# A change to a kernel

A Trainium2 kernel in raw Bass. Each change is traced through the code before it is run; then its result is given, and at the end why.

## The inputs

From the reference program:

~~~python
D_MODEL = 1024
BATCH = 1
SEQ = 1024
DEPTH = 1
DEC_BATCH = 8
DEC_SEQ = 1
PAST_LEN = 256
PAGE_SIZE = 128
N_HEADS = 8
HEAD_DIM = 64
V_DIM = 2 * HEAD_DIM
QK_WIDTH = N_HEADS * 2 * HEAD_DIM
ATTN_WIDTH = N_HEADS * V_DIM
ROPE_THETA = 10000.0
Q_BLOCK = 128
POOL_WINDOWS = (2, 4, 8, 16)
POOL_GROUPS = len(POOL_WINDOWS)
POOL_GROUP_DIM = 128
POOL_WIDTH = POOL_GROUPS * POOL_GROUP_DIM
POOL_OUT_DIM = D_MODEL // POOL_GROUPS
POOL_BUF = max(POOL_WINDOWS) - 1
N_BRANCHES = 2
IN_COLS = 2 * QK_WIDTH + ATTN_WIDTH + POOL_WIDTH + N_BRANCHES * D_MODEL
N_GROUPS = 4
EXPERTS_PER_GROUP = 4
N_EXPERTS = N_GROUPS * EXPERTS_PER_GROUP
TOP_K_IN_GROUP = 2
EXPERT_FF = D_MODEL // 4
LN_EPS = 1e-5
SUBLN_EPS = 1e-5
N_MOD = 6
kernel_name = "hybrid_pool_diffattn_hmoe_decode_step"
~~~

The reference program's inputs, by name, type and shape:

~~~text
x_prompt: float32 [1, 1024, 1024]
x_sample: float32 [8, 1, 1024]
cache_k: float32 [1, 20, 128, 8, 2, 64]
cache_v: float32 [1, 20, 128, 8, 128]
state_pool: float32 [1, 8, 15, 512]
page_table: int32 [8, 2]
c_prompt: float32 [1, 1024]
c_sample: float32 [8, 1024]
w_ada: float32 [1, 1024, 6144]
b_ada: float32 [1, 6144]
w_in: float32 [1, 1024, 5632]
lambda_q1: float32 [1, 64]
lambda_k1: float32 [1, 64]
lambda_q2: float32 [1, 64]
lambda_k2: float32 [1, 64]
subln_g: float32 [1, 128]
w_pool: float32 [1, 4, 128, 256]
pool_scale: float32 [1, 1024]
w_out: float32 [1, 1024, 1024]
ln1_g: float32 [1, 1024]
ln1_b: float32 [1, 1024]
w_group: float32 [1, 1024, 4]
b_group: float32 [1, 4]
w_router: float32 [1, 1024, 16]
b_router: float32 [1, 16]
w_e_gate: float32 [1, 16, 1024, 256]
w_e_up: float32 [1, 16, 1024, 256]
w_e_down: float32 [1, 16, 256, 1024]
ln2_g: float32 [1, 1024]
ln2_b: float32 [1, 1024]
~~~

## The kernel

This version passes the check below. Parts that the changes do not touch are left out, as marked.

~~~python
from contextlib import ExitStack
import numpy as np
import concourse.bass as bass
from concourse import mybir
F32 = mybir.dt.float32
F32R = mybir.dt.float32r
BF16 = mybir.dt.bfloat16
I32 = mybir.dt.int32
U32 = mybir.dt.uint32
ALU = mybir.AluOpType
ACT = mybir.ActivationFunctionType
AX = mybir.AxisListType
P = 128
D = 1024
KC = D // P
SEQ = 1024
NS = 8
T = SEQ + NS
PIECE = T // 3
NT = SEQ // P
# ... lines 21 to 35 left out
NMOD = 6
# ... lines 37 to 78 left out
    def __init__(self, sem, per, first=0):
        self.sem, self.per, self.first = sem, per, first
    def wait(self, eng, h, k):
        eng.wait_ge(self.sem, h * self.per + (self.first + k + 1))
    def wait_first(self, eng, k):
        eng.wait_ge(self.sem, k + 1)
class Chain:
    def __init__(self, eng, sem):
        self.eng, self.sem, self.base, self.n = eng, sem, 0, 0
# ... lines 88 to 91 left out
    def loop(self, start, end, per):
        chain = self
        class _Loop:
# ... lines 95 to 100 left out
            def __exit__(self, *a):
                r = self.cm.__exit__(*a)
                used = chain.n - self.before
                assert used == per or a[0], ("chained instructions in a turn", used)
# ... lines 105 to 110 left out
def _build(nc, ctx, I, O):
    def sb(name, shape, dt):
        return ctx.enter_context(nc.sbuf_tensor(name, shape, dt))
    def sem(name):
        return ctx.enter_context(nc.semaphore(name))
# ... lines 116 to 125 left out
    class Pool_:
        def __init__(self, t, size):
            self.t, self.size, self.at = t, size, 0
        def take(self, n, *dims):
            a = self.t[:, self.at:self.at + n]
            self.at += n
            assert self.at <= self.size, (self.at, self.size)
            if len(dims) == 2:
                a = a.rearrange("p (a b) -> p a b", a=dims[0])
            if len(dims) == 3:
                a = a.rearrange("p (a b c) -> p a b c", a=dims[0], b=dims[1])
            return a
# ... lines 138 to 141 left out
    S = ctx.enter_context(nc.psum_tensor("S", [P, 2048], F32))
    TB = [ctx.enter_context(nc.psum_tensor(f"T{i}", [P, 512], F32)) for i in range(2)]
    OB = ctx.enter_context(nc.psum_tensor("OB", [P, 512], F32))
    PB = ctx.enter_context(nc.psum_tensor("PB", [P, 512], F32))
    Sb = [S[:, 512 * i:512 * i + 512] for i in range(4)]
# ... lines 147 to 150 left out
    sublng = smp.take(1)
    pscale = smp.take(8)
    modT = smp.take(144, 16, 9)
# ... lines 154 to 168 left out
    pt = sb("pt", [1, 16], I32)
    mod_d = dram("mod_d", [9, NMOD * D])
# ... lines 171 to 176 left out
    x_p = I["x_prompt"].rearrange("b s d -> (b s) d")
    x_s = I["x_sample"].rearrange("b s d -> (b s) d")
    w_in = I["w_in"][0].rearrange("(k p) n -> p k n", p=P)
    w_ada = I["w_ada"][0].rearrange("(k p) n -> p k n", p=P)
# ... lines 181 to 186 left out
    ck = I["cache_k"][0].rearrange("n p h m d -> n p h (m d)")
    cv = I["cache_v"][0]
# ... lines 189 to 192 left out
    waits_apart = sem("waits_apart")
    def apart(eng):
        eng.sem_inc(waits_apart, 1)
    v_chain, a_chain, p_chain = sem("vector_chain"), sem("scalar_chain"), sem("gpsimd_chain")
    f = Pool_(F, NF)
# ... lines 198 to 212 stand in the diff
    r_heads = r.at
    ld_c = sem("ld_c")
    ld_ada = [sem(f"ld_ada{i}") for i in range(3)]
    ld_x = sem("ld_x")
    ld_small = sem("ld_small")
    ada_done = sem("ada_done")
    ada_row = sem("ada_row")
    ada_st = [sem(f"ada_st{i}") for i in range(3)]
    cT_done, silu_done, cT_copied = sem("cT_done"), sem("silu_done"), sem("cT_copied")
    modT_done, modT_copied = sem("modT_done"), sem("modT_copied")
# ... lines 223 to 228 left out
    ubuf = [f.take(16 + T) for _ in range(2)]
    sA = f.take(16 + SEQ)
    sB = f.take(16 + SEQ)
    pooled = f.take(T)
    poolo = [f.take(T) for _ in range(2)]
    stt = f.take(512)
# ... lines 235 to 242 stand in the diff
    plr = [r1.take(T) for _ in range(2)]
    wpr = [r1.take(256) for _ in range(2)]
    w_landed = [sem(f"w_landed{i}") for i in range(2)]
    w_hi = Event(sem("w_hi"), 5, 4)
    w_lo = Event(sem("w_lo"), 5, 4)
    piece_ready = Event(sem("piece_ready"), 15, 12)
    piece_copied = Event(sem("piece_copied"), 15, 12)
# ... lines 250 to 262 left out
    cosT, sinT = cossin[:, 0, :], cossin[:, 1, :]
# ... lines 264 to 272 left out
    wraw2 = [f.take(KC * P, KC, P) for _ in range(2)]
    wraw = wraw2
    assert f_pool <= f.at - 2 * KC * P
    swp = f.take(PIECE)
# ... lines 277 to 284 left out
    r2.at = r_heads
# ... lines 286 to 310 left out
    mt32 = [f.take(D, KC, P) for _ in range(2)]
# ... lines 312 to 315 left out
    h2T = f.take(D, KC, P)
    g1b, sc2b, sh2b, l1g, l1b = [f.take(D) for _ in range(5)]
    r3 = Pool_(R, NR)
    wo = [r3.take(KC * D, KC, D) for _ in range(2)]
    mhl = [[r3.take(D, KC, P) for _ in range(2)] for _ in range(2)]
    wrgv = f.take(KC * 20, KC, 20)
# ... lines 322 to 354 left out
    assert f.at <= 4096
# ... lines 356 to 359 left out
    raw_g = [f.take(KC * FF, KC, FF) for _ in range(2)]
    raw_u = [f.take(KC * FF, KC, FF) for _ in range(2)]
# ... lines 362 to 367 left out
    gu = [[r4.take(KC * 512, KC, 512) for _ in range(2)] for _ in range(2)]
    dn = [[r4.take(2 * D, 2, D) for _ in range(2)] for _ in range(2)]
    hg = [[r4.take(D, KC, P) for _ in range(2)] for _ in range(2)]
# ... lines 371 to 382 left out
    f = Pool_(F, NF)
    x5 = [f.take(D) for _ in range(2)]
    ya = [f.take(D) for _ in range(3)]
    yb = [f.take(D) for _ in range(3)]
# ... lines 387 to 394 stand in the diff
    tab5 = sem("tab5")
    out_ready = sem("out_ready")
    m5_used = sem("m5_used")
    def landed_value(h, c):
# ... lines 399 to 401 left out
    COLS = (QC, KCOL, VC, GPC, GAC)
    def piece_bank(n, first):
        return Sb[n % 4] if first else {9: Sb[3], 11: Sb[1], 12: Sb[0], 13: Sb[3]}.get(n, PB)
    block = ctx.enter_context(nc.Block())
    @block.sync
    def _(sp):
        with nc.allow_non_contiguous_dma(reason="small tables by feature"):
# ... lines 409 to 430 stand in the diff
                before = -1 if c == 0 else c - 2 if c > 1 else -2
                w_lo.wait(sp, h, before)
                w_hi.wait(sp, h, before)
                col = h * P + COLS[c]
                sp.dma_start(wraw2[c % 2], w_in[:, :, bass.ds(col, P)]).then_inc(w_landed[c % 2], 16)
            def wchunk(col, b, landed):
                sp.dma_start(wraw[b], w_in[:, :, bass.ds(col, P)]).then_inc(w_landed[b], 16)
            sp.dma_start(stt[0:120, :], I["state_pool"][0].rearrange("b r c -> (b r) c")).then_inc(ld_pool, 16)
            for g in range(4):
                if g >= 2:
                    w_hi.wait_first(sp, g - 2)
                    w_lo.wait_first(sp, g - 2)
# ... lines 443 to 451 stand in the diff
            sp.wait_ge(state_st, 16)
            stage_end(sp, 1)
            def pages(h, table, landed):
                apart(sp)
                for n in range(16):
                    page = sp.value_load(pt[0:1, n:n + 1], min_val=0, max_val=N_PHYS - 1)
# ... lines 458 to 484 left out
            wov = I["w_out"][0].rearrange("(k p) n -> p k n", p=P)
# ... lines 486 to 490 left out
            def tile3(t, b, rows, wait):
# ... lines 492 to 497 left out
                sp.dma_start(x3[b][0:rows, :], (x_p[bass.ds(t * P, rows), :] if rows == P else x_s)).then_inc(x3_landed[b], 16)
# ... lines 499 to 506 left out
            sp.dma_start(g1b, mod_d[0:1, 2 * D:3 * D].to_broadcast([P, D])).then_inc(tab_landed, 16)
            sp.dma_start(l1g, I["ln1_g"].to_broadcast([P, D])).then_inc(tab_landed, 16)
            sp.dma_start(l1b, I["ln1_b"].to_broadcast([P, D])).then_inc(tab_landed, 16)
            sp.dma_start(sh2b, mod_d[0:1, 3 * D:4 * D].to_broadcast([P, D])).then_inc(tab_landed, 16)
            sp.dma_start(sc2b, mod_d[0:1, 4 * D:5 * D].to_broadcast([P, D])).then_inc(tab_landed, 16)
            sp.dma_start(wrgv[:, :, 0:4], I["w_group"][0].rearrange("(k p) n -> p k n", p=P)).then_inc(tab_landed, 16)
            sp.dma_start(wrgv[:, :, 4:20], I["w_router"][0].rearrange("(k p) n -> p k n", p=P)).then_inc(tab_landed, 16)
            sp.dma_start(brg[:, 0:4], I["b_group"].to_broadcast([P, 4])).then_inc(tab_landed, 16)
            sp.dma_start(brg[:, 4:20], I["b_router"].to_broadcast([P, 16])).then_inc(tab_landed, 16)
# ... lines 516 to 521 left out
            sp.dma_start(g1b[0:NS, :], mod_d[1:9, 2 * D:3 * D]).then_inc(tab_landed, 16)
            sp.dma_start(sh2b[0:NS, :], mod_d[1:9, 3 * D:4 * D]).then_inc(tab_landed, 16)
            sp.dma_start(sc2b[0:NS, :], mod_d[1:9, 4 * D:5 * D]).then_inc(tab_landed, 16)
# ... lines 525 to 528 left out
            def experts(n, b, i):
                tile = i + b * HALF
                e = sp.value_load(te[0:1, bass.ds(tile, 1)], min_val=0, max_val=NE - 1)
                def gate_up():
                    sp.dma_start(raw_g[b], I["w_e_gate"][0, bass.ds(e, 1)].rearrange("a (k p) n -> p (a k) n", p=P)).then_inc(e_landed[b], 16)
                    sp.dma_start(raw_u[b], I["w_e_up"][0, bass.ds(e, 1)].rearrange("a (k p) n -> p (a k) n", p=P)).then_inc(e_landed[b], 16)
                def down():
                    sp.dma_start(raw_d[b], I["w_e_down"][0, bass.ds(e, 1)].rearrange("a (k p) n -> p (a k) n", p=P)).then_inc(d_landed[b], 16)
# ... lines 537 to 564 left out
            sp.dma_start(g2b, mod_d[0:1, 5 * D:6 * D].to_broadcast([P, D])).then_inc(tab5, 16)
            sp.dma_start(l2g, I["ln2_g"].to_broadcast([P, D])).then_inc(tab5, 16)
            sp.dma_start(l2b, I["ln2_b"].to_broadcast([P, D])).then_inc(tab5, 16)
            for t in range(NT + 1):
# ... lines 569 to 571 left out
                sp.dma_start(x5[t % 2][0:rows, :], x1_d[t * P:t * P + rows, :]).then_inc(x5_landed[t % 2], 16)
            sp.wait_ge(m5_used, NT)
            sp.dma_start(g2b[0:NS, :], mod_d[1:9, 5 * D:6 * D]).then_inc(tab5, 16)
            sp.wait_ge(out_st[0], ST5 + 16 * 5)
            sp.wait_ge(out_st[1], ST5 + 16 * 4)
    @block.tensor
    def _(pe):
        mm, tr = nc.tensor.matmul, nc.tensor.transpose
        def mm3(out, w, m, start=True, stop=True):
            mm(out, w[0], m[1], start=start, stop=False)
            mm(out, w[1], m[0], start=False, stop=False)
            return mm(out, w[0], m[0], start=False, stop=stop)
        pe.wait_ge(ld_c, 48)
        pe.wait_ge(silu_done, 1)
        for k in range(KC):
# ... lines 587 to 592 stand in the diff
                pe.wait_ge(modT_copied, n)
# ... lines 594 to 610 stand in the diff
                    pe.wait_ge(h_full, m - 1)
# ... lines 612 to 617 stand in the diff
        last.then_inc(xT_done, 1)
        stage_end(pe, 0)
        def piece(b, s, bank, low):
            x = [t[:, :, s * PIECE:(s + 1) * PIECE] for t in hT]
            for k in range(KC):
                mm(bank[:, 0:PIECE], whl[b][0][:, k, :], x[1][:, k, :], start=(k == 0), stop=False)
                mm(bank[:, 0:PIECE], whl[b][0][:, k, :], x[0][:, k, :], start=False, stop=False)
            low()
            for k in range(KC):
                last = mm(bank[:, 0:PIECE], whl[b][1][:, k, :], x[0][:, k, :], start=False, stop=(k == KC - 1))
            return last
        pe.wait_ge(ld_pool, 16)
        for g in range(4):
# ... lines 631 to 642 stand in the diff
                for s in range(3):
                    n = 6 * g + 3 * c + s
                    if n >= 2:
# ... lines 646 to 651 stand in the diff
                n = 3 * g + s
                if n >= 4:
# ... lines 654 to 661 stand in the diff
            if n % 3 == 0:
                w_hi.wait(pe, h, c)
            if first:
                piece_copied.wait(pe, h, n - 4)
            elif n in (11, 12):
                ln_done.wait(pe, h - 1, 12 - n)
            else:
                piece_copied.wait(pe, h, {9: 7, 10: 8, 13: 9, 14: 10}.get(n, n - 1))
            piece(c % 2, n % 3, piece_bank(n, first), lambda: w_lo.wait(pe, h, c) if n % 3 == 0 else None).then_inc(piece_ready.sem, 1)
        def kv_rows(h, n):
            if n == 0:
                piece_rope.wait(pe, h, 5)
                piece_copied.wait(pe, h, 8)
# ... lines 675 to 684 left out
        def scores(h, i):
            L = (i + 1) * P
            for m in range(2):
                for a in range(0, L, 512):
# ... lines 689 to 691 left out
                    mm(out, q[0], k[1], start=True, stop=False)
                    mm(out, q[1], k[0], start=False, stop=False)
                    if a + 512 >= L:
                        mm(S[:, m * SEQ + i * P:m * SEQ + L], identb[:, :], maskb[:, :], start=False, stop=False)
                    last = mm(out, q[0], k[0], start=False, stop=True)
            last.then_inc(s_ready.sem, 1)
        def groups(h, i, part):
            p = i // 2
            at = p * (p + 1) // 2
            def turn(g):
                n = at + g
# ... lines 703 to 717 left out
            def product(g):
                n = at + g
# ... lines 720 to 723 left out
                for j in range(2):
                    last = mm3(OB[:, 0:256], [v[:, 2 * g + j, :] for v in vhl], [w[:, j, :] for w in wt[n % 2]],
# ... lines 726 to 739 left out
        def step(h, nxt, first):
            qk_hi.wait(pe, h, 0)
            qk_lo.wait(pe, h, 0)
            if first:
                piece_copied.wait(pe, h, 14)
            else:
                ln_done.wait(pe, h, -1)
                piece_copied.wait(pe, h, 12)
# ... lines 748 to 750 left out
            for b in range(2):
                last = mm(TB[b][:, :], ones, Bd[:, 4 * b:4 * b + 4, :], start=True, stop=True)
            last.then_inc(qbc_ready.sem, 1)
            for i in range(8):
# ... lines 755 to 778 left out
                if i == 2:
# ... lines 780 to 782 left out
                    mm(TB[1][0:16, PAST:PAST + 1], sE[:, :, :], ones[:, 0:1], start=True, stop=True).then_inc(sT_ready.sem, 1)
                if i == 4:
# ... lines 785 to 789 left out
                    mm(TB[1][0:NS, 32:33], const("sel")[0:16, :], ps32[0:16, PAST:PAST + 1], start=True, stop=True)\
                        .then_inc(pnT_ready.sem, 1)
                if i == 6:
# ... lines 793 to 795 left out
                    for n in range(16):
                        mm(TB[0][0:NS, 0:P], W8[:, n, :], KV[:, n, :], start=(n == 0), stop=False)
                    mm(TB[0][0:NS, 0:P], dgw[0:NS, :], vso[0:NS, :], start=False, stop=True).then_inc(os_ready.sem, 1)
# ... lines 799 to 805 left out
            for s in range(3):
                mm(Sb[s][:, 0:PIECE], ones, sq[:, s * PIECE:(s + 1) * PIECE], start=True, stop=True).then_inc(ms_ready.sem, 1)
# ... lines 808 to 824 left out
        def project(n, b, rows, first=False):
# ... lines 826 to 829 left out
            for q in range(2):
                for k in range(KC):
# ... lines 832 to 834 left out
                    last = mm3(S[0:rows, 1024 * b + 512 * q:1024 * b + 512 * q + 512], [m[:, k, 0:rows] for m in mhl[b]],
                               [w[:, k, 512 * q:512 * q + 512] for w in wo], start=(k == 0), stop=(k == KC - 1))
            last.then_inc(wout_ready, 1)
        def turn_rows3(n, b, rows):
            pe.wait_ge(h2_done, n + 1)
            for k in range(KC):
                last = tr(TB[k // 4][:, (k % 4) * P:(k % 4) * P + rows], h2t[b][0:rows, k * P:(k + 1) * P], ident[0:rows, 0:rows])
            last.then_inc(h2T_ready, 1)
        def router(n, rows):
            pe.wait_ge(h2T_copied, n + 1)
            pe.wait_ge(rl_used, n + 1)
            for k in range(KC):
                last = mm(PB[0:rows, 0:20], h2T[:, k, 0:rows], wrgv[:, k, :], start=(k == 0), stop=(k == KC - 1))
# ... lines 848 to 870 left out
        mm(TB[0][:, 0:144], trib[:, :], Mb[:, :], start=True, stop=True)
        mm(TB[1][:, 0:144], onesb[:, :], Mb[:, :], start=True, stop=True).then_inc(pos_ready, 1)
        stage_end(pe, 3)
        def turn_rows(n, b, landed, later):
# ... lines 875 to 877 left out
            for k in range(KC):
# ... lines 879 to 882 left out
        def gate_up(n, b, later):
# ... lines 884 to 887 left out
            for q in range(2):
# ... lines 889 to 891 left out
                for k in range(4 * q, 4 * q + 4):
                    last = mm3(Sb[b], [x[:, k, :] for x in hg[b]], [w[:, k, :] for w in gu[b]], start=(k == 0), stop=(k == KC - 1))
            last.then_inc(gu_used, 1)
        def turn_act(n, later):
# ... lines 896 to 898 left out
            for c in range(2):
                last = tr(PB[:, c * P:(c + 1) * P], av[:, c * P:(c + 1) * P], ident)
            last.then_inc(avT_ready, 1)
        def down(n, b, later):
# ... lines 903 to 908 left out
            for q in range(2):
                for c in range(2):
                    last = mm3(Sb[2 + q], [a[:, c, :] for a in aT], [w[:, c, 512 * q:512 * q + 512] for w in dn[b]],
                               start=(c == 0), stop=(c == 1))
            last.then_inc(dn_used, 1)
        def tile4(n, b, landed, before, more=True):
# ... lines 915 to 933 left out
    def _(act):
# ... lines 935 to 938 left out
        def act_(out, in_, func=ACT.Copy, **kw):
            return nc.scalar.activation(out, in_, func, **kw)
        act.wait_ge(ld_c, 48)
        act_(crow[0:9, :], crow[0:9, :], ACT.Silu).then_inc(silu_done, 1)
# ... lines 943 to 961 stand in the diff
            if g >= 2:
                piece_ready.wait_first(act, 3 * (g - 2) + 2)
            act_(whl[g % 2][0], wraw[g % 2]).then_inc(w_hi.sem, 1)
        def pooling(g):
            act.wait_ge(uT_ready, g + 1)
            if g:
                act.wait_ge(u_st, 32 * g)
            act_(upo[0:BUF, :], OB[0:BUF, 0:P]).then_inc(uT_copied, 1)
            act_(uso[0:NS, :], OB[0:NS, P:2 * P]).then_inc(uT_copied, 1)
            act.wait_ge(uT_copied, 2 * g + 2)
            act.dma_start(O[4][0, 0, :, g * P:(g + 1) * P], upo[0:BUF, :]).then_inc(u_st, 16)
            act.dma_start(O[7][0, :, BUF - 1, g * P:(g + 1) * P], uso[0:NS, :]).then_inc(u_st, 16)
            act.wait_ge(wp_landed, 16)
            if g:
                act.wait_ge(pool_ready, 6 * g)
            act_(wpr[0], wp32[:, g, :]).then_inc(pl_hi, 1)
            act.wait_ge(pooled_done, g + 1)
            act_(plr[0], pooled).then_inc(pl_hi, 1)
            for c in range(2):
                ch = 2 * g + c
                if ch >= 2:
                    act.wait_ge(pool_st[c], 16 * g)
                for s in range(3):
                    n = 3 * ch + s
                    act.wait_ge(pool_ready, n + 1)
                    act_(poolo[c][:, s * PIECE:(s + 1) * PIECE], TB[n % 2][:, 0:PIECE], ACT.Copy, scale=pscale[:, ch:ch + 1])\
                        .then_inc(pool_out, 1)
                act.wait_ge(pool_out, 3 * ch + 3)
                act.dma_start(pool_d[ch], poolo[c]).then_inc(pool_st[c], 16)
        w_split(0)
        for g in range(4):
            if g < 3:
                w_split(g + 1)
            if g >= 2:
                act.wait_ge(pool_split, 2 * (g - 1))
                act.wait_ge(uT_ready, g - 1)
            for s in range(3):
                n = 3 * g + s
                piece_ready.wait_first(act, n)
                act_(ubuf[g % 2][:, 16 + s * PIECE:16 + (s + 1) * PIECE], Sb[n % 4][:, 0:PIECE]).then_inc(piece_copied.sem, 1)
            if g:
                pooling(g - 1)
        pooling(3)
        stage_end(act, 1)
        def split(h, c):
            act.wait_ge(w_landed[c % 2], landed_value(h, c))
            if c == 0:
                piece_ready.wait(act, h, -1)
            elif c == 1:
                piece_ready.wait(act, h, -4 if not isinstance(h, int) or h else -1)
            else:
                piece_ready.wait(act, h, 3 * (c - 2) + 2)
            sig(act_(whl[c % 2][0], wraw2[c % 2]), w_hi, h, c)
        def take(h, n, first=False):
            if not first:
                if n == 0:
                    qk_lo.wait(act, h, -1)
                if n == 3:
                    kt_ready.wait(act, h, -1)
            piece_ready.wait(act, h, n)
            bank = piece_bank(n, first)
            cols = slice((n % 3) * PIECE, (n % 3 + 1) * PIECE)
            if n < 6:
                dst = (q32, k32)[n // 3][:, cols]
                sig(act_(dst, bank[:, 0:PIECE]), piece_copied, h, n)
                if n:
                    piece_rope.wait(act, h, n - 1)
                for g, src in enumerate((1, 0, 3, 2)):
                    last = act_(swp[32 * g:32 * g + 32, :], dst[32 * src:32 * src + 32, :])
                sig(last, swap_done, h, n)
            elif n < 9:
                sig(act_(v32[:, cols], bank[:, 0:PIECE]), piece_copied, h, n)
            else:
                sig(act_(gate[(n - 9) // 3][:, cols], bank[:, 0:PIECE], ACT.Sigmoid), piece_copied, h, n)
# ... lines 1036 to 1069 left out
        def groups(h, i, part):
            p = i // 2
            at = p * (p + 1) // 2
            for g in (range(min(p + 1, 2)) if part == 0 else range(2, p + 1)):
                n = at + g
# ... lines 1075 to 1080 left out
            pv_done.wait(act, h, at + p)
            sig(act_(O32[:, 256 * p:256 * p + 256], OB[:, 0:256]), o_copied, h, p)
        def step(h, nxt, first):
# ... lines 1084 to 1122 left out
            for s in range(3):
                ms_ready.wait(act, h, s)
                t_ready.wait(act, h, 9)
                sig(act_(rst[:, s * PIECE:(s + 1) * PIECE], Sb[s][:, 0:PIECE], ACT.Ln, scale=1.0 / P, bias=const("eps")), ln_done, h, s)
# ... lines 1127 to 1181 left out
        for k in range(KC):
# ... lines 1183 to 1219 left out
        def silu4(n, b, later):
# ... lines 1221 to 1223 left out
            act_(silu, Sb[b][:, 0:FF], ACT.Silu).then_inc(silu_ok, 1)
# ... lines 1225 to 1231 left out
        def act_hi(n, later):
# ... lines 1233 to 1235 left out
            act_(aT[0], PB[:, 0:FF].rearrange("p (a b) -> p a b", a=2)).then_inc(avT_hi, 1)
# ... lines 1237 to 1246 left out
        def tile4(n, b, i, before, more=True, ahead=True):
# ... lines 1248 to 1280 left out
        def store5(t):
            act.wait_ge(out_ready, t + 1)
            act.dma_start(y_p[t * P:(t + 1) * P, :] if t < NT else y_s, o5[t % 2][0:P if t < NT else NS, :]).then_inc(out_st[t % 2], 16)
# ... lines 1284 to 1293 left out
    def _(dve):
        V = Chain(dve, v_chain)
        TT, TS, STT = nc.vector.tensor_tensor, nc.vector.tensor_scalar, nc.vector.scalar_tensor_tensor
# ... lines 1297 to 1299 left out
        def mark(ins, semaphore, value):
            ins.then_inc(semaphore, 1)
            dve.wait_ge(semaphore, value)
        def rsum(out, in_):
            return nc.vector.tensor_reduce(out, in_, AX.X, ALU.add)
# ... lines 1305 to 1311 left out
        dve.wait_ge(cT_done, 1)
        nc.vector.tensor_copy(sTc, TB[0][:, 0:72].rearrange("p (a b) -> p a b", a=8)).then_inc(cT_copied, 1)
        def h_part(m):
            dve.wait_ge(xT_done, m + 1)
# ... lines 1316 to 1335 stand in the diff
        dve.wait_ge(h_hi, 17)
        V(TT(hT[1][:, :, SEQ:T], hs32, hT[0][:, :, SEQ:T].bitcast(F32), ALU.subtract))
        dve.wait_ge(ld_small, 16 * 8)
        V(TT(lamv[:, 0, :], lamv[:, 0, :], lamv[:, 1, :], ALU.mult))
        V(TT(lamv[:, 1, :], lamv[:, 2, :], lamv[:, 3, :], ALU.mult))
        mark(rsum(lamt[:, 2:4], lamv[:, 0:2, :]), lam_sum, 1)
        dve.wait_ge(lam_exp, 1)
        V(TT(neglam, lamt[:, 1:2], lamt[:, 0:1], ALU.subtract))
        V(TS(neglam, neglam, LAM_INIT, None, ALU.subtract))
        V(TT(coef, const("coef_b"), neglam, ALU.mult))
        V(TT(coef, coef, const("coef_a"), ALU.add))
        V(TS(sublng, sublng, 1.0 - LAM_INIT, None, ALU.mult))
        stage_end(dve, 0)
        V(nc.vector.memset(ubuf[0][:, 0:16], 0.0))
        V(nc.vector.memset(ubuf[1][:, 0:16], 0.0))
        V(nc.vector.memset(sA[:, 0:16], 0.0))
# ... lines 1352 to 1357 stand in the diff
            cur = ub
            for l in range(g + 1):
                w, dst = 1 << l, (sA, sB)[l % 2]
                V(TT(dst[:, 16:16 + SEQ], cur[:, 16:16 + SEQ], cur[:, 16 - w:16 - w + SEQ], ALU.add))
                cur = dst
            V(TT(cur[:, 16:32], cur[:, 16:32], const("corr")[:, 16 * g:16 * g + 16], ALU.mult))
            V(STT(out=pooled[:, 0:SEQ], in0=cur[:, 16:16 + SEQ], scalar=1.0 / win, in1=ub[:, 16:16 + SEQ], op0=ALU.mult, op1=ALU.subtract))
            V(rsum(ssum, stall[:, g, :].rearrange("p (b r) -> p b r", b=NS)[:, :, 16 - win:BUF]))
# ... lines 1366 to 1375 stand in the diff
            dst = (q32, k32)[n // 3][:, cols]
            swap_done.wait(dve, h, n)
            V(TT(dst, dst, cosT[:, cols], ALU.mult))
            V(TT(swp, swp, sinT[:, cols], ALU.mult))
            sig(TT(dst, dst, swp, ALU.add), piece_rope, h, n)
# ... lines 1381 to 1388 left out
        def sample_queries(h):
            V(nc.vector.tensor_copy(qs, q32[:, SEQ:T]))
            V(nc.vector.tensor_copy(ks, k32[:, SEQ:T]))
            sig(TT(Bd, ident.rearrange("p (o f) -> p o f", o=1).to_broadcast([P, 8, P]),
                   qs.rearrange("p (b o) -> p b o", o=1).to_broadcast([P, 8, P]), ALU.mult), bd_done, h, 0)
        def maxima(h, i):
# ... lines 1395 to 1397 left out
            sig(TS(nmax, nmax, -SCALE, None, ALU.mult), smax, h, i)
        def combine(h, i):
# ... lines 1400 to 1409 left out
            V(TS(w, Pr[:, 0, 0:L], resum[:, 0:1], None, ALU.mult))
            sig(STT(out=w, in0=Pr[:, 1, 0:L], scalar=resum[:, 1:2], in1=w, op0=ALU.mult, op1=ALU.add), comb, h, i)
        def groups(h, i, part):
            p = i // 2
            at = p * (p + 1) // 2
            for g in (range(min(p + 1, 2)) if part == 0 else range(2, p + 1)):
                n = at + g
                wt_hi.wait(dve, h, n)
                sig(TT(wt[n % 2][1], TB[n % 2][:, :].rearrange("p (a b) -> p a b", a=2), wt[n % 2][0].bitcast(F32), ALU.subtract), wt_lo, h, n)
        def page_products(h):
            qbc_ready.wait(dve, h, 0)
            dve.wait_ge(k_landed, (h + 1) * 256)
            for q in range(2):
                kv = KV[:, 8 * q:8 * q + 8, :].rearrange("p (b j) f -> p b j f", j=2)
                qb = TB[q][:, :].rearrange("p (b o f) -> p b o f", b=4, o=1).to_broadcast([P, 4, 2, P])
                sig(TT(kv, kv, qb, ALU.mult), qbc_used, h, q)
        def page_scores(h):
# ... lines 1427 to 1430 left out
            sig(TT(sE, qs.rearrange("p (b o) -> p b o", o=1).to_broadcast([P, 8, 2]),
                   const("half").rearrange("p (o m) -> p o m", o=1).to_broadcast([P, 8, 2]), ALU.mult), sT_done, h, 0)
        def page_max(h):
            sT_ready.wait(dve, h, 0)
            V(rmax(snm[0:16, :], TB[1][0:16, 0:PAST + 1]))
            sig(TS(snm[0:16, :], snm[0:16, :], -SCALE, None, ALU.mult), smx_done, h, 0)
        def page_weights(h):
# ... lines 1438 to 1440 left out
            sig(TS(ps32[0:16, 0:PAST + 1], ps32[0:16, 0:PAST + 1], srs[0:16, :], None, ALU.mult), pn_done, h, 0)
        def page_columns(h):
            pnT_ready.wait(dve, h, 0)
            V(rsum(wsum.rearrange("p j b -> p (j b)"), TB[1][:, 0:32].rearrange("p (n m) -> p n m", m=2)))
            V(TT(W8.rearrange("p (b j) c -> p b j c", j=2),
                 const("delta").rearrange("p (b o c) -> p b o c", b=8, o=1).to_broadcast([P, 8, 2, 8]),
                 wsum.rearrange("p j (b o) -> p b j o", o=1).to_broadcast([P, 8, 2, 8]), ALU.mult))
            sig(TS(dgw[0:NS, :], ident[0:NS, 0:NS], TB[1][0:NS, 32:33], None, ALU.mult), w8_done, h, 0)
        def merge_gates(h):
            sq_done.wait(dve, h, 0)
            osT_copied.wait(dve, h, 0)
            piece_copied.wait(dve, h, 8)
            dve.wait_ge(poolc_landed, (h + 1) * 16)
            V(STT(out=O32, in0=O32, scalar=sublng, in1=gate[1], op0=ALU.mult, op1=ALU.mult))
            sig(TT(poolc, poolc, gate[0], ALU.mult), merged, h, 0)
        def merge(h):
            rst_done.wait(dve, h, 0)
            V(TT(O32, O32, rst, ALU.mult))
            sig(TT(poolc, poolc, O32, ALU.add), merged, h, 1)
        def step(h, nxt):
            maxima(h, 0)
            for i in range(8):
# ... lines 1463 to 1467 left out
                if i < 6 and nxt:
                    rope(h + 1, i)
# ... lines 1470 to 1494 left out
        for n in range(6):
            rope(0, n)
# ... lines 1497 to 1505 left out
        for k in range(KC):
            dve.wait_ge(wo_hi, k + 1)
            mark(TT(wo[1][:, k, :], wo32[:, k % 4, :], wo[0][:, k, :].bitcast(F32), ALU.subtract), wo_lo, k + 1)
        dve.wait_ge(tab_landed, 16 * 9)
        V(TS(g1b, g1b, 1.0, None, ALU.add))
        V(TS(sc2b, sc2b, 1.0, None, ALU.add))
        V(nc.vector.memset(rlv, 0.0))
        dve.sem_inc(rl_used, 1)
        def normalise(y, rows, n, gain):
# ... lines 1515 to 1517 left out
            mark(nc.vector.bn_aggr(mv[0:rows, :], stat[0:rows, :, :].rearrange("p a b -> p (a b)")), var_done, n + 1)
            dve.wait_ge(std_done, n + 1)
            V(nc.vector.reciprocal(rstd1[0:rows, :], rstd1[0:rows, :]))
            V(TS(y[0:rows, :], y[0:rows, :], mv[0:rows, 0:1], rstd1[0:rows, :], ALU.subtract, ALU.mult))
            return TT(y[0:rows, :], y[0:rows, :], gain[0:rows, :], ALU.mult)
        def norm3(n, b, rows, before):
            dve.wait_ge(wout_ready, n + 1)
            mark(TT(y3[0:rows, :], S[0:rows, 1024 * b:1024 * b + 1024], g1b[0:rows, :], ALU.mult), wout_used, n + 1)
            dve.wait_ge(x3_landed[b], before * 16 + (X3 + 16))
            V(STT(out=y3[0:rows, :], in0=x3[b][0:rows, :], scalar=ALPHA, in1=y3[0:rows, :], op0=ALU.mult, op1=ALU.add))
# ... lines 1528 to 1531 left out
            mark(TT(x1t[b][0:rows, :], y3[0:rows, :], l1b[0:rows, :], ALU.add), x1_ready, n + 1)
        def logits(n, rows):
            dve.wait_ge(rl_ready, n + 1)
            mark(TT(rlv[0:rows, bass.ds(n, 1), :].rearrange("p a n -> p (a n)"), PB[0:rows, 0:20], brg[0:rows, :], ALU.add), rl_used, n + 2)
# ... lines 1536 to 1545 left out
        V(TS(g1b[0:NS, :], g1b[0:NS, :], 1.0, None, ALU.add))
        V(TS(sc2b[0:NS, :], sc2b[0:NS, :], 1.0, None, ALU.add))
# ... lines 1548 to 1550 left out
        def bc(a, n):
            return a.rearrange("p (t o) -> p t o", o=1).to_broadcast([P, 9, n])
        dec = const("dec").rearrange("p (o n) -> p o n", o=1).to_broadcast([P, 9, 4])
# ... lines 1554 to 1561 left out
        mark(TT(rt36[1], gl, bc(r9[0], 4), ALU.subtract), route_exp, 1)
        hg44 = oh_g.rearrange("p t (g o) -> p t g o", o=1).to_broadcast([P, 9, 4, 4])
# ... lines 1564 to 1568 left out
        V(STT(out=esel, in0=oh1, scalar=-BIG, in1=esel, op0=ALU.mult, op1=ALU.add))
        first_max(esel, r9[3], slotf[:, :, 0:4], oh2)
        mark(TT(r9[3], r9[3], r9[2], ALU.subtract), route_exp, 2)
        for M, oh in ((M14, oh1), (M24, oh2)):
            V(TT(M, hg44, oh.rearrange("p t (o e) -> p t o e", o=1).to_broadcast([P, 9, 4, 4]), ALU.mult))
        V(TT(M12, M1, M2, ALU.add))
        mark(TT(Mb[:, :].rearrange("p (t e) -> p t e", t=9), M12, bc(const("valid"), 16), ALU.mult), m_mask, 1)
        dve.wait_ge(route_exp_done, 2)
        V(rsum(r9[0], rt36[0]))
        V(TS(r9[3], r9[2], 1.0, None, ALU.add))
# ... lines 1579 to 1584 left out
        for t in range(9):
            V(TT(pref[:, t + 1, :], pref[:, t, :], TB[1][:, 16 * t:16 * t + 16], ALU.add))
        V(TS(cnti[:, :], pref[:, 9, :], float(P - 1), None, ALU.add))
        V(TS(cnti[:, :], cnti[:, :], 7, 7, ALU.arith_shift_right, ALU.logical_shift_left))
        sums = [cnt, tef[:, 0, :]]
        V(nc.vector.tensor_copy(sums[0], cnti[:, :]))
        for l in range(4):
            w, a, o = 1 << l, sums[l % 2], sums[(l + 1) % 2] if l < 3 else base[:, 1:NE + 1]
            V(nc.vector.tensor_copy(o[:, 0:w], a[:, 0:w]))
            V(TT(o[:, w:NE], a[:, w:NE], a[:, 0:NE - w], ALU.add))
        V(TT(slotf, TB[0][:, 0:144].rearrange("p (t e) -> p t e", t=9), pref[:, 0:9, :], ALU.add))
        V(TT(slotf, slotf, base[:, 0:16].rearrange("p (o e) -> p o e", o=1).to_broadcast([P, 9, 16]), ALU.add))
# ... lines 1597 to 1602 left out
        mark(nc.vector.tensor_copy(toku[:, :], const("tok")), slots_done, 1)
        V(TT(tef, base[:, 1:17].rearrange("p (o e) -> p o e", o=1).to_broadcast([P, 32, 16]),
             const("start").rearrange("p (j o) -> p j o", o=1).to_broadcast([P, 32, 16]), ALU.is_le))
        V(rsum(te32, tef))
        V(TS(te[:, :], te32[0:1, :], float(NE - 1), None, ALU.min))
# ... lines 1608 to 1613 left out
        def gated(n, b, later):
# ... lines 1615 to 1617 left out
            TT(av, silu, Sb[b][:, FF:2 * FF], ALU.mult).then_inc(av_done, 1)
        def act_lo(n):
            dve.wait_ge(avT_hi, n + 1)
            TT(aT[1], PB[:, 0:FF].rearrange("p (a b) -> p a b", a=2), aT[0].bitcast(F32), ALU.subtract).then_inc(avT_lo, 1)
# ... lines 1622 to 1630 left out
        def tile4(n, b, before, more=True):
# ... lines 1632 to 1651 left out
        V(TS(g2b, g2b, 1.0, None, ALU.add))
        for t in range(NT + 1):
            b, rows = t % 2, P if t < NT else NS
            if t == NT:
                dve.wait_ge(tab5, 64)
                V(TS(g2b[0:NS, :], g2b[0:NS, :], 1.0, None, ALU.add))
# ... lines 1658 to 1662 left out
            V(STT(out=m[0:rows, :], in0=yb[t % 3][0:rows, :], scalar=w2c[0:rows, t:t + 1], in1=ya[t % 3][0:rows, :], op0=ALU.mult, op1=ALU.add))
            V(TT(m[0:rows, :], m[0:rows, :], g2b[0:rows, :], ALU.mult))
            dve.wait_ge(x5_landed[b], LD5 + 16 * (t // 2 + 1))
# ... lines 1666 to 1668 left out
    def _(pool):
# ... lines 1670 to 1675 left out
        for g in range(4):
            pool.wait_ge(w_landed[g % 2], 16 * (g // 2 + 1))
            w_hi.wait_first(pool, g)
            nc.gpsimd.tensor_tensor(whl[g % 2][1], wraw[g % 2], whl[g % 2][0].bitcast(F32), ALU.subtract).then_inc(w_lo.sem, 1)
        w_lo.wait_first(pool, 3)
        stage_end(pool, 1)
        def split(h, c):
            pool.wait_ge(w_landed[c % 2], landed_value(h, c))
            w_hi.wait(pool, h, c)
            nc.gpsimd.tensor_tensor(whl[c % 2][1], wraw2[c % 2], whl[c % 2][0].bitcast(F32), ALU.subtract).then_inc(w_lo.sem, 1)
# ... lines 1686 to 1698 left out
        def second_input(n, b, rows, before):
# ... lines 1700 to 1704 left out
            nc.gpsimd.tensor_tensor(h2t[b][0:rows, :], h2t[b][0:rows, :], sh2b[0:rows, :], ALU.add).then_inc(h2_done, 1)
# ... lines 1706 to 1719 left out
        pool.wait_ge(wo_lo, KC)
# ... lines 1721 to 1768 left out
        for t in range(NT + 1):
# ... lines 1770 to 1773 left out
            if t >= 2:
                pool.wait_ge(out_st[b], ST5 + 16 * (t // 2))
            nc.gpsimd.tensor_tensor(o5[b][0:rows, :], m5[b][0:rows, :], l2b[0:rows, :], ALU.add).then_inc(out_ready, 1)
# ... lines 1777 to 1782 left out
def kernel(**inputs):
# ... lines 1784 to 1787 left out
    cst, rope = constants()
    for name in INS + ["cst", "rope"]:
        a = np.ascontiguousarray(cst if name == "cst" else rope if name == "rope" else inputs[name])
        arrays[f"in_{name}"] = a
        ins[name] = nc.dram_tensor(f"in_{name}", a.shape, mybir.dt.from_np(a.dtype), kind="ExternalInput").ap()
# ... lines 1793 to 1796 left out
~~~

## The check

Each version is built for the chip and then run in the instruction-level simulator with its race detector on. The run must end, and the outputs must be finite and agree with the reference within bounds. A version can fail by a data race, a semaphore race, a deadlock, NaN or inf, wrong values, a read of memory that it has not written, or a refusal by the build. The simulator fills memory that was never written with NaN and refuses most reads of bytes that still belong to an earlier tile.

## Change 1, to the kernel above

~~~diff
--- before.py
+++ after.py
@@ -198,15 +198,24 @@
     cossin = f.take(2 * T, 2, T)
     xr = f.take(9 * D, 9, D)
     crow = f.take(D)
-    modrow = [crow[:, 256 * b:256 * b + 256] for b in range(3)]
-    badab = [f.take(256) for _ in range(3)]
+    AW = 256
+    modrow = [crow[:, D - AW * (b + 1):D - AW * b] for b in range(3)]
+    ada_from = f.at - 3 * AW
+    badab = [f.take(AW) for _ in range(3)]
     sTc = f.take(72, 8, 9)
-    AW = 256
-    adaw = [f.take(KC * AW, KC, AW) for _ in range(3)]
+    adaw = [f.take(KC * AW, KC, AW) for _ in range(2)]
+    ada_to = f.at
+    adaw.append(f.take(KC * AW, KC, AW))
     h32 = [f.take(512) for _ in range(2)]
     lamv = f.take(256, 4, 64)
     hs32 = f.take(64, 8, 8)
     NADA = NMOD * D // AW
+    EARLY = 8
+    CHUNK = [0, 4, 1, 5, 2, 6, 3, 7] + list(range(EARLY, NADA))
+    ABUF = [n % 3 for n in range(EARLY)] + [n % 2 for n in range(EARLY, NADA)]
+    def ada_turn(n):
+        return ABUF[:n + 1].count(ABUF[n])
+    ADA_TURNS = [ABUF.count(b) for b in range(3)]
     r = Pool_(R, NR)
     hT = [r.take(KC * T, KC, T) for _ in range(2)]
     whl = [[r.take(KC * P, KC, P) for _ in range(2)] for _ in range(2)]
@@ -235,8 +244,10 @@
     stall = f.take(480, 4, 120)
     ssum = f.take(8)
     wp32 = f.take(1024, 4, 256)
+    uso = f.take(128)
+    assert f.at <= ada_from
+    f.at = ada_to
     upo = f.take(128)
-    uso = f.take(128)
     f_pool = f.at
     r1 = Pool_(R, NR)
     r1.at = r_heads
@@ -387,8 +398,8 @@
     m5 = [f.take(D) for _ in range(2)]
     o5 = [f.take(D) for _ in range(2)]
     g2b, l2g, l2b = [f.take(D) for _ in range(3)]
-    x5_landed, LD5 = ld_ada[0:2], 32 * (NADA // 3)
-    out_st, ST5 = ada_st[0:2], 16 * (NADA // 3)
+    x5_landed, LD5 = ld_ada[0:2], 32 * ADA_TURNS[0]
+    out_st, ST5 = ada_st[0:2], 16 * ((NADA - EARLY) // 2)
     y5_landed, Y5 = [xg_landed[0], xg_landed[1], tok_st], [16 * (SLOT_TILES // 2), 16 * (SLOT_TILES // 2), 32 * (NT + 1)]
     scaled5, SC5 = pooled_done, 4
     gained5, GA5 = pool_ready, 24
@@ -409,22 +420,33 @@
             sp.dma_start(cst[:, :], I["cst"]).then_inc(ld_c, 16)
             sp.dma_start(crow[0:1, :], I["c_prompt"]).then_inc(ld_c, 16)
             sp.dma_start(crow[1:9, :], I["c_sample"]).then_inc(ld_c, 16)
-            for n in range(NADA):
-                b = n % 3
-                if n >= 3:
-                    sp.wait_ge(ada_row, n - 2)
-                sp.dma_start(adaw[b], w_ada[:, :, n * AW:(n + 1) * AW]).then_inc(ld_ada[b], 16)
-                sp.dma_start(badab[b][0:9, 0:AW], I["b_ada"][:, n * AW:(n + 1) * AW].to_broadcast([9, AW])).then_inc(ld_ada[b], 16)
-                if n < NT:
-                    sp.dma_start(xr[:, n, :], x_p[n * P:(n + 1) * P, :]).then_inc(ld_x, 16)
-                if n == NT:
-                    sp.dma_start(xr[0:NS, NT, :], x_s).then_inc(ld_x, 16)
-                    sp.dma_start(cossin, I["rope"]).then_inc(ld_small, 16)
-                    sp.dma_start(sublng, I["subln_g"][0].rearrange("(p o) -> p o", o=1)).then_inc(ld_small, 16)
-                    sp.dma_start(pscale, I["pool_scale"][0].rearrange("(k p) -> p k", p=P)).then_inc(ld_small, 16)
-                    sp.dma_start(pt[:, :], I["page_table"].rearrange("b j -> (b j)").rearrange("(o n) -> o n", o=1)).then_inc(ld_small, 16)
-                    for m, name in enumerate(("lambda_q1", "lambda_k1", "lambda_q2", "lambda_k2")):
-                        sp.dma_start(lamv[:, m, :], I[name].to_broadcast([P, 64])).then_inc(ld_small, 16)
+            def mod_store(n):
+                sp.dma_start(mod_d[:, CHUNK[n] * AW:(CHUNK[n] + 1) * AW], modrow[ABUF[n]][0:9, 0:AW]).then_inc(ada_st[ABUF[n]], 16)
+            def ada(n):
+                b, col = ABUF[n], CHUNK[n] * AW
+                if ada_turn(n) > 1:
+                    sp.wait_ge(ada_row, max(m for m in range(n) if ABUF[m] == b) + 1)
+                if n >= EARLY + 2:
+                    mod_store(n - 2)
+                sp.dma_start(adaw[b], w_ada[:, :, col:col + AW]).then_inc(ld_ada[b], 16)
+                sp.dma_start(badab[b][0:9, 0:AW], I["b_ada"][:, col:col + AW].to_broadcast([9, AW])).then_inc(ld_ada[b], 16)
+            ada(0)
+            ada(1)
+            for t in range(NT):
+                sp.dma_start(xr[:, t, :], x_p[t * P:(t + 1) * P, :]).then_inc(ld_x, 16)
+                if t == 3:
+                    ada(2)
+            sp.dma_start(xr[0:NS, NT, :], x_s).then_inc(ld_x, 16)
+            for n in range(3, EARLY):
+                ada(n)
+            sp.dma_start(cossin, I["rope"]).then_inc(ld_small, 16)
+            sp.dma_start(sublng, I["subln_g"][0].rearrange("(p o) -> p o", o=1)).then_inc(ld_small, 16)
+            sp.dma_start(pscale, I["pool_scale"][0].rearrange("(k p) -> p k", p=P)).then_inc(ld_small, 16)
+            sp.dma_start(pt[:, :], I["page_table"].rearrange("b j -> (b j)").rearrange("(o n) -> o n", o=1)).then_inc(ld_small, 16)
+            for m, name in enumerate(("lambda_q1", "lambda_k1", "lambda_q2", "lambda_k2")):
+                sp.dma_start(lamv[:, m, :], I[name].to_broadcast([P, 64])).then_inc(ld_small, 16)
+            ada(EARLY)
+            ada(EARLY + 1)
             sp.wait_ge(ld_small, 16 * 8)
             stage_end(sp, 0)
             def chunk(h, c):
@@ -443,9 +465,19 @@
                 wchunk(UC + g * P, g % 2, None)
                 if g == 1:
                     sp.dma_start(wp32, I["w_pool"][0].rearrange("g p n -> p g n")).then_inc(wp_landed, 16)
+                if g >= 1:
+                    ada(EARLY + 2 * g)
+                    ada(EARLY + 2 * g + 1)
             sp.dma_start(O[7][0, :, 0:BUF - 1, :], I["state_pool"][0, :, 1:BUF, :]).then_inc(state_st, 16)
             chunk(0, 0)
             chunk(0, 1)
+            for n in range(EARLY + 8, NADA):
+                ada(n)
+            for n in range(NADA - 2, NADA):
+                sp.wait_ge(ada_row, n + 1)
+                mod_store(n)
+            for b in range(2):
+                sp.wait_ge(ada_st[b], 16 * ((NADA - EARLY) // 2))
             for b in range(2):
                 sp.wait_ge(pool_st[b], 16 * 4)
             sp.wait_ge(u_st, 16 * 8)
@@ -587,6 +619,11 @@
             last = tr(TB[0][:, 9 * k:9 * k + 9], crow[0:9, k * P:(k + 1) * P], ident[0:9, 0:9])
         last.then_inc(cT_done, 1)
         pe.wait_ge(cT_copied, 1)
+        def ada(n, bank):
+            pe.wait_ge(ld_ada[ABUF[n]], 32 * ada_turn(n))
+            for k in range(KC):
+                last = mm(bank[0:9, 0:AW], sTc[:, k, :], adaw[ABUF[n]][:, k, :], start=(k == 0), stop=(k == KC - 1))
+            last.then_inc(ada_done, 1)
         def modulation(n):
             pe.wait_ge(ada_row, n + 1)
             if n:
@@ -594,17 +631,8 @@
             for q in range(2):
                 last = tr(OB[:, 9 * q:9 * q + 9], modrow[n % 3][0:9, q * P:(q + 1) * P], ident[0:9, 0:9])
             last.then_inc(modT_done, 1)
-        for n in range(NADA):
-            pe.wait_ge(ld_ada[n % 3], 32 * (n // 3 + 1))
-            if n >= 4:
-                pe.wait_ge(ada_row, n - 3)
-            for k in range(KC):
-                last = mm(Sb[n % 4][0:9, 0:AW], sTc[:, k, :], adaw[n % 3][:, k, :], start=(k == 0), stop=(k == KC - 1))
-            last.then_inc(ada_done, 1)
-            if 1 <= n <= 8:
-                modulation(n - 1)
-            if n >= 8:
-                m = n - 8
+        def x_columns(q):
+            for m in range(4 * q, 4 * q + 4):
                 if m == 0:
                     pe.wait_ge(ld_x, 16 * 9)
                 if m >= 2:
@@ -612,6 +640,16 @@
                 for t in range(4):
                     last = tr(TB[m % 2][:, t * P:(t + 1) * P], xr[:, 4 * (m % 2) + t, (m // 2) * P:(m // 2 + 1) * P], ident)
                 last.then_inc(xT_done, 1)
+        for n in range(EARLY):
+            if n >= 4:
+                pe.wait_ge(ada_row, n - 3)
+            ada(n, Sb[n % 4])
+            if n >= 1:
+                modulation(n - 1)
+            if n >= 2 and n % 2 == 0:
+                x_columns(n // 2 - 1)
+        modulation(EARLY - 1)
+        x_columns(EARLY // 2 - 1)
         pe.wait_ge(modT_copied, 8)
         for k in range(KC):
             last = tr(OB[:, NS * k:NS * k + NS], xr[0:NS, NT, k * P:(k + 1) * P], ident[0:NS, 0:NS])
@@ -631,12 +669,17 @@
             last = tr(TB[0][:, 120 * g:120 * g + 120], stt[0:120, g * P:(g + 1) * P], ident[0:120, 0:120])
         last.then_inc(stT_ready, 1)
         pe.wait_ge(stT_copied, 1)
-        def pooling(g):
+        def late(n):
+            if n >= EARLY + 2:
+                pe.wait_ge(ada_row, n - 1)
+            ada(n, PB[:, AW * (n % 2):AW * (n % 2) + AW])
+        def turn_u(g):
             piece_copied.wait_first(pe, 3 * g + 2)
             if g:
                 pe.wait_ge(uT_copied, 2 * g)
             tr(OB[0:BUF, 0:P], ubuf[g % 2][:, 16 + SEQ - BUF:16 + SEQ], ident)
             tr(OB[0:NS, P:2 * P], ubuf[g % 2][:, 16 + SEQ:16 + T], ident).then_inc(uT_ready, 1)
+        def pooling(g):
             pe.wait_ge(pool_split, 2 * (g + 1))
             pe.wait_ge(pl_hi, 2 * (g + 1))
             for c in range(2):
@@ -646,6 +689,8 @@
                         pe.wait_ge(pool_out, n - 1)
                     mm3(TB[n % 2][:, 0:PIECE], [w[:, c * P:(c + 1) * P] for w in wpr],
                         [x[:, s * PIECE:(s + 1) * PIECE] for x in plr]).then_inc(pool_ready, 1)
+        late(EARLY)
+        late(EARLY + 1)
         for g in range(4):
             w_hi.wait_first(pe, g)
             for s in range(3):
@@ -654,8 +699,17 @@
                     piece_copied.wait_first(pe, n - 4)
                 piece(g % 2, s, Sb[n % 4], lambda: w_lo.wait_first(pe, g)).then_inc(piece_ready.sem, 1)
             if g:
+                turn_u(g - 1)
+            late(EARLY + 2 * g + 2)
+            late(EARLY + 2 * g + 3)
+            if g:
                 pooling(g - 1)
+        turn_u(3)
+        for n in range(EARLY + 10, EARLY + 14):
+            late(n)
         pooling(3)
+        for n in range(EARLY + 14, NADA):
+            late(n)
         stage_end(pe, 1)
         def proj(h, n, first=False):
             c = n // 3
@@ -943,19 +997,13 @@
         def h_hi_part(m):
             act.wait_ge(h_full, m + 1)
             act_(hT[0][:, m // 2, 512 * (m % 2):512 * (m % 2) + 512], h32[m % 2]).then_inc(h_hi, 1)
-        for n in range(NADA):
-            act.wait_ge(ada_row, n + 1)
-            act.dma_start(mod_d[:, n * AW:(n + 1) * AW], modrow[n % 3][0:9, 0:AW]).then_inc(ada_st[n % 3], 16)
-            if n >= 9:
-                h_hi_part(n - 9)
-        h_hi_part(15)
+        for m in range(16):
+            h_hi_part(m)
         act.wait_ge(hs_ready, 1)
         act_(hT[0][:, :, SEQ:T], hs32).then_inc(h_hi, 1)
         act.wait_ge(lam_sum, 1)
         act_(lamt[:, 0:2], lamt[:, 2:4], ACT.Exp).then_inc(lam_exp, 1)
         act.wait_ge(h_hi, 17)
-        for b in range(3):
-            act.wait_ge(ada_st[b], 16 * NADA // 3)
         stage_end(act, 0)
         def w_split(g):
             act.wait_ge(w_landed[g % 2], 16 * (g // 2 + 1))
@@ -1316,20 +1364,26 @@
             if m >= 2:
                 dve.wait_ge(h_lo, m - 1)
             mark(TS(h32[m % 2], TB[m % 2][:, :], modT[:, 8 + m // 2, 0:1], modT[:, m // 2, 0:1], ALU.mult, ALU.add), h_full, m + 1)
-        for n in range(NADA):
+        def ada_sum(n, bank):
             dve.wait_ge(ada_done, n + 1)
-            if n >= 3:
-                dve.wait_ge(ada_st[n % 3], 16 * (n // 3))
-            mark(TT(modrow[n % 3][0:9, 0:AW], Sb[n % 4][0:9, 0:AW], badab[n % 3][0:9, 0:AW], ALU.add), ada_row, n + 1)
-            if 1 <= n <= 8:
-                dve.wait_ge(modT_done, n)
-                mark(nc.vector.tensor_copy(modT[:, 2 * n - 2:2 * n, :], OB[:, 0:18].rearrange("p (a b) -> p a b", a=2)),
-                     modT_copied, n)
-            if n == 8:
-                mark(TS(modT[:, 8:16, :], modT[:, 8:16, :], 1.0, None, ALU.add), modT_copied, 9)
-            if n >= 9:
-                h_part(n - 9)
-        h_part(15)
+            if n >= EARLY + 2:
+                dve.wait_ge(ada_st[ABUF[n]], 16 * ((n - EARLY) // 2))
+            mark(TT(modrow[ABUF[n]][0:9, 0:AW], bank[0:9, 0:AW], badab[ABUF[n]][0:9, 0:AW], ALU.add), ada_row, n + 1)
+        def mod_columns(n):
+            c = CHUNK[n]
+            dve.wait_ge(modT_done, n + 1)
+            mark(TS(modT[:, 2 * c:2 * c + 2, :], OB[:, 0:18].rearrange("p (a b) -> p a b", a=2), 1.0 if c >= 4 else 0.0, None, ALU.add),
+                 modT_copied, n + 1)
+        for n in range(EARLY):
+            ada_sum(n, Sb[n % 4])
+            if n >= 1:
+                mod_columns(n - 1)
+            if n >= 2 and n % 2 == 0:
+                for m in range(2 * n - 4, 2 * n):
+                    h_part(m)
+        mod_columns(EARLY - 1)
+        for m in range(12, 16):
+            h_part(m)
         dve.wait_ge(xT_done, 17)
         V(TT(hs32, OB[:, 0:64].rearrange("p (k b) -> p k b", k=8), modT[:, 8:16, 1:9], ALU.mult))
         mark(TT(hs32, hs32, modT[:, 0:8, 1:9], ALU.add), hs_ready, 1)
@@ -1352,6 +1406,10 @@
         V(nc.vector.memset(sB[:, 0:16], 0.0))
         dve.wait_ge(stT_ready, 1)
         mark(nc.vector.tensor_copy(stall, TB[0][:, 0:480].rearrange("p (g n) -> p g n", g=4)), stT_copied, 1)
+        def late(n):
+            ada_sum(n, PB[:, AW * (n % 2):AW * (n % 2) + AW])
+        late(EARLY)
+        late(EARLY + 1)
         for g, win in enumerate(WIN):
             ub = ubuf[g % 2]
             piece_copied.wait_first(dve, 3 * g + 2)
@@ -1366,10 +1424,14 @@
             us = ub[:, 16 + SEQ:16 + T]
             V(TT(ssum, ssum, us, ALU.add))
             mark(STT(out=pooled[:, SEQ:T], in0=ssum, scalar=1.0 / win, in1=us, op0=ALU.mult, op1=ALU.subtract), pooled_done, g + 1)
+            for n in {0: range(10, 14), 1: range(14, 16), 2: range(16, 18), 3: range(18, 22)}[g]:
+                late(n)
             dve.wait_ge(pl_hi, 2 * g + 1)
             mark(TT(wpr[1], wp32[:, g, :], wpr[0].bitcast(F32), ALU.subtract), pool_split, 2 * g + 1)
             dve.wait_ge(pl_hi, 2 * g + 2)
             mark(TT(plr[1], pooled, plr[0].bitcast(F32), ALU.subtract), pool_split, 2 * g + 2)
+        for n in range(22, NADA):
+            late(n)
         stage_end(dve, 1)
         def rope(h, n):
             cols = slice((n % 3) * PIECE, (n % 3 + 1) * PIECE)
~~~

### Trace

**Step 1. The hunks, in order.**
- Allocation: `modrow` now uses crow columns 768:1024, 512:768, 256:512. `ada_from` and `ada_to` mark the adaLN region. `adaw[2]` moves behind `ada_to`. `EARLY`, `CHUNK`, `ABUF`, `ada_turn`, `ADA_TURNS` are new.
- Stage 1 allocation: `uso` comes before the assert, `upo` goes at `ada_to`.
- Stage 5 bases: `LD5`, `ST5`.
- SP: `ada(n)` and `mod_store(n)`; loads 0..9 in stage 0, the rest in stage 1, and stores move here from ACT.
- PE: `ada`, `x_columns`, `late` into halves of `PB`; `turn_u` is split from `pooling`.
- ACT: stores and `ada_st` waits go.
- DVE: `ada_sum`, `mod_columns`, `late`.

**Step 2. Space.** `cossin` 2064, `xr` 9216, `crow` 1024 end at 12304, so `ada_from` = 12304 - 768 = 11536. `badab` 768, `sTc` 72, two `adaw` 4096 give `ada_to` = 17240. Stage 1 takes 2096 + 1040 + 1040 + 1032 + 2064 + 512 + 480 + 8 + 1024 + 128 = 9424. If it starts after `cossin` (the start line is left out), it ends at 11488, 48 elements below 11536. `f_pool` becomes 17368, and `assert f_pool <= f.at - 2 * KC * P` depends on takes that are left out; no total can be formed. Given that assert, `wraw` lies above `adaw[1]`.

**Step 3. Counts.** `NADA` = 24. `ABUF` is 0,1,2,0,1,2,0,1 and then 0,1 alternating, so turns are 11, 11, 2. `LD5` = 352 equals 32 × 11 for both reused semaphores. Stores cover n = 8..23, eight per buffer: `ST5` = 128. Chunks 0..7 are columns 0..2047 and are no longer stored; the printed reads of `mod_d` begin at `2 * D`. Consistent.

**Step 4. Is the early modulation ordered properly?** `CHUNK` 0,4,1,5 pairs shift and scale. At DVE n = 2, `mod_columns(0)` and `mod_columns(1)` have written modT 0,1 and 8,9, and `h_part(0..3)` uses `m // 2` = 0,1 with 8,9. At n = 4 it needs chunks 1 and 5, which are turns 2 and 3, done by then. The last four run after `mod_columns(7)`. The `+1.0` for c >= 4 replaces the old addition. Overwriting `modrow[0]` at n = 3 follows `mod_columns(1)`, which waited for `modT_done` 2, so the transposes of row 0 have been read. `OB` is reused only after `modT_copied`. Closed.

**Step 5. Early waits.** PE `x_columns(0)` at n = 2 needs nine `ld_x` loads; SP issues them after turns 0..2 without an `ada_row` wait before `xr[8]`. Turn 3 waits for `ada_row` 1, given by DVE before its n = 2. `xT_done`, `h_full`, `h_hi` advance in the same m order on the three engines. The `h_lo` producer is left out. No cycle shows.

**Step 6. Late loads and stores.** SP `ada(10)` waits for `ada_row` 9, stores row 8 from `modrow[0]`, then loads `adaw[0]` and `badab[0]`. Row 9 of the count means PE finished reading `adaw[0]` and DVE finished `badab[0]`. DVE turn 10 waits for `ada_st[0]` 16, which is store 8. Turn 22 waits for 112, which is stores 8 through 20. The tail stores 22 and 23, and SP waits for 128 on both, before the later reads of `mod_d` on the same sequencer. Each `ld_ada` wait asks for every increment issued so far. Closed by these lines.

**Step 7. Can stage 1 deadlock?** PE order: 8,9; pieces 0; 10,11; pieces 1, `turn_u(0)`, 12,13, `pooling(0)`; pieces 2, `turn_u(1)`, 14,15, `pooling(1)`; pieces 3, `turn_u(2)`, 16,17, `pooling(2)`; `turn_u(3)`, 18..21, `pooling(3)`, 22,23. DVE takes 10..13 in g = 0 before `pool_split`, and PE reaches 13 before `pooling(0)` asks for that split. Pieces 1 need only `w_hi` 2, from ACT before its pooling. SP loads 12 and 13 after `wchunk` 2, needing `ada_row` 11 and 12, which follow pieces 0. Turns 18..21 need `uT_copied` 6 for `turn_u(3)`; ACT `pooling(2)` gives it after `uT_ready` 3, already issued. Turn 20 needs `ada_row` 19, which DVE gives in g = 3 once `pl_hi` 6 has come. It drains.

**Step 8. The halves of PB.** `late(n)` on PE writes `PB[:, AW * (n % 2):AW * (n % 2) + AW]` on partitions 0..8. `PB` is `[P, 512]` F32: 2 KiB, exactly one bank. Both halves are therefore the same bank and the same quadrant. The early turns used `Sb[n % 4]`, four separate banks. Does anything hold turn n+1's matmuls while DVE reads turn n?

First trip: PE `late(8)` finishes and raises `ada_done` to 9. DVE then runs `TT(modrow[0][0:9, 0:AW], bank[0:9, 0:AW], ...)`, reading PB columns 0:256. PE goes on to `late(9)`; the guard `if n >= EARLY + 2` is false, and the only wait is `ld_ada[1]` 96, whose load was issued in stage 0. Its eight matmuls write PB columns 256:512, unordered with that DVE read.

Middle trip: `late(13)` waits for `ada_row` 12, which is row 11 done. DVE's read for turn 12 may still be running. Last trip: `late(23)` waits for `ada_row` 22, with turn 22 unread. The guard protects the same half only.

The Trainium skill's PSUM page says that a TensorE write and a VectorE access to one bank and quadrant at once collide even at disjoint columns, that readers mostly get wrong data, and that PSUM must be guarded by bank. Nothing in the printed lines orders these two.

**Step 9. Does `start=True` on one half harm the other half's values?** It clears the bits of the whole bank, but each group is complete before the next begins on PE, and data stays. Values alone survive; the fault is the overlap.

**Step 10. Remaining places.** `pooling` and `turn_u` use `TB` and `OB`, with the old waits kept. ACT's removed `ada_st` waits are replaced by SP's. The operands of `mod_columns` are legal: one PSUM input, SBUF output.

**Step 11. Weighing.** Waits and counts close, and the space rests partly on an unseen assert. The fault met first is expected at the opening of stage 1: PE's turn 9 writes the PB bank while DVE reads turn 8 from it, with no order between them, recurring on later pairs. The forecast is a PSUM bank conflict reported as a data race.

Verdict before the run: it fails with a data race (chance of passing: 27 in 100).

### Result

The version failed with a data race.

~~~text
PsumBankConflict: PSUM bank conflict (core 0): DVE READ(PB) and the earlier PE WRITE(PB) both use PSUM bank 7, partitions 0-31, and nothing orders them: the earlier instruction is PE instruction #180 and engine DVE is only synchronized with PE instructions through #172.
Prior Instruction I-2283 :  PE Matmult out=[dt.float32@PB_set+256:[[512, 9], [1, 256]]] in=[dt.float32@F_set+16984:[[20700, 128], [1, 256]], dt.float32@F_set+13135:[[20700, 128], [1, 9]]] start_tensor_calc=False stop_tensor_calc=True tile_size=(128, 32) tile_position=(0, 0)  update:S[ada_done]++1
Current Instruction I-7844 : DVE TensorTensor wait:S[ada_done]>=9 out=[dt.float32@F_set+12048:[[20700, 9], [1, 256]]] in=[dt.float32@PB_set:[[512, 9], [1, 256]], dt.float32@F_set+12304:[[20700, 9], [1, 256]]] op=AluOpType.add  update:S[ada_row]++1
~~~

## Trying a fix

Step 8 found this: DVE I-7844 is turn 8, reading PB columns 0:256 on `ada_done` 9; PE I-2283 is the last matmul of turn 9, at PB+256 in the same bank 7, partitions 0-31. A guard for every late turn after the first must cover the whole bank.

~~~diff
--- before.py
+++ after.py
@@ -671,6 +671,6 @@
         pe.wait_ge(stT_copied, 1)
         def late(n):
-            if n >= EARLY + 2:
-                pe.wait_ge(ada_row, n - 1)
+            if n > EARLY:
+                pe.wait_ge(ada_row, n)
             ada(n, PB[:, AW * (n % 2):AW * (n % 2) + AW])
         def turn_u(g):
~~~

Row count n is raised only when DVE has read turn n - 1, so each late group finds PB free. The risk is a deadlock: PE turns 11, 15, 17 and 19 now need DVE turns 10, 14, 16 and 18. Those need copied pieces and `pl_hi` up to 0, 2, 4 and 6, all supplied by PE work placed earlier, and turn 13 still precedes `pooling(0)`. No count changes. A fault hidden behind this one, in unseen lines, is the main doubt. Chance of passing: 84 in 100.

The patched version passed the check.

The passing run confirms the order and that no deadlock hides behind it; the patched version was not run on a chip. The patch cures the fault, since the wait on row n spans the whole bank. It gives up the overlap that the two halves of `PB` were meant to allow: no late turn's matmuls now run during DVE's add of the turn before. The try's list of turns leaves out turn 23, which now needs DVE turn 22 and so `pl_hi` 8; `turn_u(3)` and `pooling(2)`, which ACT needs for that count, come earlier on PE. The printed lines show no other place to mend.

## Why change 1 failed

The rule is on the Trainium skill's PSUM page: guard PSUM by bank and quadrant, disjoint columns included. By that page overlapping accesses on a chip raise an error and mostly corrupt the read. Before the change, `Sb[n % 4]` rotated over four banks, and `ada_row, n - 3` held each bank until its last read was done.

The trace in hindsight. The forecast was right, for the real cause. Step 8 decided it, in its first trip.

False in step 8: "the only wait is `ld_ada[1]` 96". Buffer 1 serves turns 1, 4, 7 and 9, so `ada_turn(9)` is 4 and the wait is 128. The load is still issued in stage 0.

False in step 7: "Pieces 1 need only `w_hi` 2". They also wait for `w_lo` 2 and, at n = 4 and 5, `piece_copied` 1 and 2.

False in step 5: "SP issues them after turns 0..2". Four tile loads precede `ada(2)`, and five loads follow it.

False in step 11: the assert is not unseen. `assert f_pool <= f.at - 2 * KC * P` is printed, and only takes that it depends on are left out. It held, since the program was built. Step 5's unseen `h_lo` producer is settled by the patched version, which keeps that code and passed.

To carry over. When a change double-buffers matmul outputs in column halves of one PSUM tensor, check whether both halves share a bank and quadrant. If they do, the next matmul and the other half's read need an order too, or the halves go to different banks.
